# A change to a kernel

A Trainium2 kernel in Tile. Each change is traced through the code before it is run; then its result is given, and at the end why.

## The inputs

From the reference program:

~~~python
D_MODEL = 1024
BATCH = 1
SEQ = 512
DEPTH = 1
CHUNK = 64
GMLP_BLOCK = 128
GMLP_GROUPS = 4
GMLP_WIDTH = D_MODEL
GMLP_GROUP_DIM = GMLP_WIDTH // GMLP_GROUPS
SB_HEADS = 16
SB_HEAD_DIM = 64
SB_WIDTH = SB_HEADS * SB_HEAD_DIM
SB_QBLOCK = 128
D_FF = 2816
N_BRANCHES = 2
D_IN = 2 * GMLP_WIDTH + 3 * SB_WIDTH + N_BRANCHES * D_MODEL
EPS = 1e-6
HEAD_DIM = 64
N_SWA_HEADS = 8
N_SWA_KV = 2
WINDOW = 128
BLOCK = 128
N_DSA_HEADS = 4
N_IDX_HEADS = 4
IDX_DIM = 64
TOPK_MAX = 256
N_MEM_HEADS = 4
MEM_LEN = 256
N_BRANCH = 3
D_FF_2 = 4 * D_MODEL
ROPE_THETA = 10000.0
SWA_WIDTH = N_SWA_HEADS * HEAD_DIM
SWA_KV_WIDTH = N_SWA_KV * HEAD_DIM
DSA_WIDTH = N_DSA_HEADS * HEAD_DIM
MEM_WIDTH = N_MEM_HEADS * HEAD_DIM
IN_SPLITS = (SWA_WIDTH, SWA_KV_WIDTH, SWA_KV_WIDTH,
             DSA_WIDTH, HEAD_DIM, HEAD_DIM,
             N_IDX_HEADS * IDX_DIM, IDX_DIM, N_IDX_HEADS,
             MEM_WIDTH, N_BRANCH * D_MODEL)
D_IN_2 = sum(IN_SPLITS)
_drawn_inputs = setup_inputs
def setup_inputs(seed=0):
    out = dict(first_inputs(seed))
    for name, value in second_inputs(seed + 1).items():
        if name != "x":
            out[name + "_2"] = value
    return out
def setup_inputs(seed=0):
    import zlib
    import numpy as np
    out = dict(_drawn_inputs(seed))
    spreads = {}
    factors = {'b_gate': 4.069,
     'gmlp_ln_g': 3.45,
     'gmlp_ln_b': 3.111,
     'g_mix_2': 4.772,
     'b_gate_2': 28.043,
     'sinks_2': 64.0,
     'g_mem_2': 8.0,
     'g_mlp_2': 8.763,
     'g_final_2': 8.246}
    for name, (base, spread) in spreads.items():
        noise = np.random.default_rng([zlib.crc32(name.encode()), seed]).standard_normal(out[name].shape)
        drawn = base * np.exp(spread * noise) if base else spread * noise
        out[name] = __import__('jax').numpy.asarray(drawn.astype(out[name].dtype))
    for name, factor in factors.items():
        out[name] = (out[name] * factor).astype(out[name].dtype)
    return out
~~~

## The kernel

This version passes the check below. Parts that the changes do not touch are left out, as marked.

~~~python
import heapq
from contextlib import ExitStack
import numpy as np
import concourse.bass as bass
import concourse.tile as tile
from concourse import mybir
from concourse._compat import with_exitstack
F32 = mybir.dt.float32
F32R = mybir.dt.float32r
I32 = mybir.dt.int32
AF = mybir.ActivationFunctionType
ALU = mybir.AluOpType
AX = mybir.AxisListType
P = 128
T = 512
D = 1024
KC = D // P
NB = T // P
FF = 2816
FF2 = 4096
EPS = 1e-6
NEG = -1e30
GONE = -3e38
TOPK = 128
VECS = [
    ("ff1_norm", 8), ("mix_norm", 8), ("ff2_norm", 8), ("final_norm", 8), ("g_mix_2", 8),
    ("g_mem_2", 8), ("g_mlp_2", 8), ("g_final_2", 8), ("b_gate", 16), ("b_gate_2", 24),
    ("gmlp_ln_g", 8), ("gmlp_ln_b", 8),
]
VOFF = {}
_o = 0
for _n, _k in VECS:
    VOFF[_n] = _o
    _o += _k
NV = _o
C_ID, C_ONE, C_CAUS, C_FREQ, C_END = 0, 128, 256, 384, 385
R_ID, R_TRI, R_NEG, R_SB, R_ROT, R_SWA, R_CAUS, R_END = 0, 128, 256, 384, 512, 640, 896, 1024
def _constants():
# ... lines 39 to 45 left out
    cf[:, C_FREQ] = freq[i % 32]
    cr = np.zeros((P, R_END), np.float32)
    cr[:, R_ID:R_ID + P] = np.eye(P)
    cr[:, R_TRI:R_TRI + P] = np.where(i[:, None] >= i[None, :], -1.0, 0.0)
    cr[:, R_NEG:R_NEG + P] = -1.0
    cr[:, R_SB:R_SB + P] = np.where(i[:, None] >= i[None, :], NEG, 0.0)
    rot = np.zeros((P, P), np.float32)
    for m in range(P):
        if m % 64 < 32:
            rot[m + 32, m] = -1.0
        else:
            rot[m - 32, m] = 1.0
    cr[:, R_ROT:R_ROT + P] = rot
    s = np.arange(2 * P)
    dist = i[:, None] + P - s[None, :]
    cr[:, R_SWA:R_SWA + 2 * P] = np.where((dist >= 0) & (dist < P), 0.0, NEG)
    cr[:, R_CAUS:R_CAUS + P] = np.where(i[None, :] > i[:, None], NEG, 0.0)
    return cf, cr
@with_exitstack
def two_blocks_kernel(ctx: ExitStack, tc: tile.TileContext, a, out, dbg=None, NS=50, NT=14, WB=3, LAS=2, LAD=6, BK=(3, 3, 2),
                      LAT={}):
    nc = tc.nc
    V, S, G, PE = nc.vector, nc.scalar, nc.gpsimd, nc.tensor
    pool = ctx.enter_context(tc.tile_pool(name="sb", bufs=1))
    psum = ctx.enter_context(tc.tile_pool(name="ps", bufs=1, space=bass.MemoryType.PSUM))
    ctx.enter_context(tc.manual_schedule(engines={mybir.EngineType.PE}))
    count = [0]
    def nm(s):
        count[0] += 1
        return f"{s}{count[0]}"
    def slot(dt=F32):
        return pool.tile([P, T], dt, tag="slot", bufs=NS, name=nm("s"))
    def tmp(dt=F32):
        return pool.tile([P, T], dt, tag="tmp", bufs=NT, name=nm("t"))
    def small(n):
        return pool.tile([P, n], F32, tag="small", bufs=24, name=nm("c"))
    def bank(tag, bufs):
        return psum.tile([P, T], F32, tag=tag, bufs=bufs, name=nm(tag))
    def pj():
        return bank("pj", BK[0])
    def pz():
        return bank("z", BK[1])
    def pm():
        return bank("m", BK[2])
    def f(x):
        return x.bitcast(F32)
    table = {"load": None, "used": []}
    order = mybir.DependencyInfo(mybir.DependencyClass.NoSync, mybir.DependencyReason.DATA)
    def use_set(name):
        i = S.preload_act_table_set(name).ins
        for u in table["used"]:
            tc.add_manual_dep(i, u.name, order, reason="table")
        table["load"], table["used"] = i, [i]
    def act(*args, **kw):
        i = S.activation(*args, **kw).ins
        tc.add_manual_dep(i, table["load"].name, order, reason="table")
        table["used"].append(i)
    def split(src, dt_slot=slot, scale=None, n=T):
        h = dt_slot(F32R)
        l = dt_slot(F32R)
        split_to(h[:, :n], l[:, :n], src, scale)
        return h, l
    def split_to(h, l, src, scale=None):
        if scale is None:
            S.activation(h, src, AF.Copy)
            V.tensor_tensor(l, src, f(h), op=ALU.subtract)
        else:
            S.activation(h, src, AF.Copy, scale=scale)
            V.scalar_tensor_tensor(l, src, scale, f(h), op0=ALU.mult, op1=ALU.subtract)
    prog = []
    clk = [0.0]
    heap = []
    seq = [0]
    def later(fn, cost, delay):
        seq[0] += 1
        heapq.heappush(heap, (clk[0] + delay, seq[0], fn, cost))
    def emit_next():
        r, _, fn, cost = heapq.heappop(heap)
        clk[0] = max(clk[0], r)
        fn()
        clk[0] += cost
    def pump():
        while heap and heap[0][0] <= clk[0]:
            emit_next()
    def mmt(n):
        return max(n, 256) / 2400.0
    def blk(units, fn):
        prog.append((units, fn))
    def do(fn):
        def g(us):
            fn()
            return iter(())
        prog.append(([], g))
    def wait(pred):
        def fn():
            while not pred():
                emit_next()
        do(fn)
    def unit(name, k0, nk, c0, w=P, rk0=None, rnk=None, rc0=None, rw=None):
        rk0 = k0 if rk0 is None else rk0
        rnk = nk if rnk is None else rnk
        rc0 = c0 if rc0 is None else rc0
        rw = w if rw is None else rw
        return (name, k0, nk, c0, w, (name, rk0, rnk, rc0, rw))
    def pair_unit(name, k0, nk, i, base=0):
        return unit(name, k0, nk, base + i * P, rc0=base + (i // 2) * 256, rw=256)
    wap = {n: v[0] for n, v in a.items() if len(v.shape) == 3}
    raws = {}
    def load_raw(key):
        name, rk0, rnk, rc0, rw = key
        r = pool.tile([P, rnk, rw], F32, tag="raw", bufs=3, name=nm("raw"))
        nc.sync.dma_start(r, wap[name][rk0 * P:(rk0 + rnk) * P, rc0:rc0 + rw].rearrange("(k p) c -> p k c", p=P))
        raws[key] = r
    def split_unit(u):
        name, k0, nk, c0, w, key = u
        r = raws[key]
        src = r[:, k0 - key[1]:k0 - key[1] + nk, c0 - key[3]:c0 - key[3] + w]
        h = pool.tile([P, nk, w], F32R, tag="wh", bufs=WB, name=nm("wh"))
        l = pool.tile([P, nk, w], F32R, tag="wl", bufs=WB, name=nm("wl"))
        split_to(h, l, src)
        return h, l
    def run():
        flat = [u for us, _ in prog for u in us]
        done = {}
        st = {"s": 0, "d": 0, "b": 0}
        def ahead():
            while st["d"] < min(st["b"] + LAD, len(flat)):
                if flat[st["d"]][5] not in raws:
                    load_raw(flat[st["d"]][5])
                st["d"] += 1
            while st["s"] < min(st["b"] + LAS, len(flat)):
                done[st["s"]] = split_unit(flat[st["s"]])
                st["s"] += 1
        ahead_ref.append(ahead)
        for us, fn in prog:
            n = len(us)
            i0 = st["b"]
            if n:
                st["b"] += n
                ahead()
            for _ in fn([done.pop(i0 + i) for i in range(n)]):
                pump()
            pump()
        while heap:
            emit_next()
    ahead_ref = []
    def mm3(o, wh, wl, xh, xl, first, last, skip=False):
        PE.matmul(o, wh, xh, start=first, stop=False, skip_group_check=skip)
        PE.matmul(o, wh, xl, start=False, stop=False, skip_group_check=skip)
        PE.matmul(o, wl, xh, start=False, stop=last, skip_group_check=skip)
    def dense(o, units, xs, n=T):
        ks = [(u, k) for u in units for k in range(u[0].shape[1])]
        for i, ((wh, wl), k) in enumerate(ks):
            xh, xl = xs[i]
            mm3(o, wh[:, k, :], wl[:, k, :], xh, xl, i == 0, i == len(ks) - 1)
            clk[0] += 3 * mmt(n)
            yield
    cf = pool.tile([P, C_END], F32, name="cf")
    nc.sync.dma_start(cf, a["const_f"])
    vrows = pool.tile([P, P], F32, name="vrows")
    V.memset(vrows, 0.0)
    x_rows = a["x"][0].rearrange("(n p) d -> p n d", p=P)
    x_in = []
    def load_x(c):
        xc = slot()
        nc.sync.dma_start(xc.rearrange("p (n d) -> p n d", n=NB), x_rows[:, :, c * P:(c + 1) * P])
        x_in.append(xc)
    def load_vec(n, k):
        src = a[n]
        if len(src.shape) == 3:
            src = src.rearrange("a b c -> a (b c)")
        if len(src.shape) == 2:
            src = src.rearrange("a b -> (a b)")
        nc.gpsimd.dma_start(vrows[VOFF[n]:VOFF[n] + k, :], src.rearrange("(k p) -> k p", p=P))
    for n, k in VECS:
        load_vec(n, k)
    for c in range(KC):
        load_x(c)
    cr = pool.tile([P, R_END], F32R, name="cr")
    for i in range(0, R_END, T):
        c0 = tmp()
        nc.gpsimd.dma_start(c0, a["const_r"][:, i:i + T])
        V.tensor_copy(cr[:, i:i + T], c0)
    ident = cf[:, C_ID:C_ID + P]
    ones = cf[:, C_ONE:C_ONE + P]
    ident_r = cr[:, R_ID:R_ID + P]
    mhalf = pool.tile([P, 8], F32, name="mhalf")
    V.memset(mhalf, -0.5)
    cols = pool.tile([P, P], F32, name="cols")
    t = pm()
    PE.transpose(t[:, :P], vrows, ident)
    V.tensor_copy(cols, t[:, :P])
    def col(name, i):
        return cols[:, VOFF[name] + i:VOFF[name] + i + 1]
    fg = pool.tile([P, 8], F32, name="fg")
    V.tensor_tensor(fg, cols[:, VOFF["final_norm"]:VOFF["final_norm"] + 8],
                    cols[:, VOFF["g_mix_2"]:VOFF["g_mix_2"] + 8], op=ALU.mult)
    bh = pool.tile([P, 40], F32, name="bh")
    V.tensor_scalar(bh, cols[:, VOFF["b_gate"]:VOFF["b_gate"] + 40], 0.5, None, op0=ALU.mult)
    xT = [pool.tile([P, T], F32, tag="xT", bufs=8, name=f"xT{c}") for c in range(KC)]
    class Norm:
        def __init__(self):
            self.gx, self.ss, self.ss2, self.rb, self.todo = [], None, None, None, []
        def when(self, fn):
            if self.rb is None:
                self.todo.append(fn)
            else:
                fn()
        def ready(self, rb):
            self.rb = rb
            for fn in self.todo:
                fn()
            self.todo = []
    def norm_chunk(n, c, g, fin=None):
        h = slot(F32R)
        l = slot(F32R)
        S.activation(h, xT[c], AF.Copy, scale=g)
        V.scalar_tensor_tensor(l, xT[c], g, f(h), op0=ALU.mult, op1=ALU.subtract)
        n.gx.append((h, l))
        norm_sq(n, c, fin)
    def norm_sq(n, c, fin=None):
        sq = tmp()
        S.activation(sq, xT[c], AF.Square)
        if n.ss is None:
            n.ss = sq
        else:
            V.tensor_tensor(sq, n.ss, sq, op=ALU.add)
            n.ss = sq
        if fin is not None:
            sq = tmp()
            S.activation(sq, xT[c], AF.Square, scale=fin)
            if n.ss2 is None:
                n.ss2 = sq
            else:
                V.tensor_tensor(sq, n.ss2, sq, op=ALU.add)
                n.ss2 = sq
    def col_sums(ss):
        p = pm()
        for b in range(NB):
            PE.matmul(p[:, 2 * b:2 * b + 2], ss[:, b * P:(b + 1) * P], ones[:, :2], start=b == 0, stop=b == NB - 1,
                      skip_group_check=True)
        return p[:, :8].rearrange("p (b e) -> p b e", e=2)[:, :, 0]
    def diag(c4):
        dg = tmp()
        for b in range(NB):
            V.tensor_scalar(dg[:, b * P:(b + 1) * P], ident, c4[:, b:b + 1], None, op0=ALU.mult)
        return dg
    def bcast(dg):
        p = pm()
        PE.matmul(p, ones, dg, start=True, stop=True)
        rb = pool.tile([P, T], F32, tag="rb", bufs=2, name=nm("rb"))
        S.activation(rb, p, AF.Copy)
        return rb
    def rsqrt4(src, scale):
        ms = small(4)
        V.tensor_scalar(ms, src, scale, EPS, op0=ALU.mult, op1=ALU.add)
        r = small(4)
        G.tensor_tensor(r, ms, mhalf[:, :4], op=ALU.pow)
        return r
    def norm_finish(n):
        def sums():
            n.col = rsqrt4(col_sums(n.ss), 1.0 / D)
            dg = diag(n.col)
            later(lambda: n.ready(bcast(dg)), 0.9, 3.2)
        later(sums, 0.45, 2.8)
    n0 = Norm()
    def turn_x(c):
        p = pz()
        for b in range(NB):
            PE.transpose(p[:, b * P:(b + 1) * P], x_in[c][:, b * P:(b + 1) * P], ident)
        V.tensor_copy(xT[c], p)
        norm_chunk(n0, c, col("ff1_norm", c))
    for c in range(KC):
        do(lambda c=c: turn_x(c))
    do(lambda: norm_finish(n0))
    def ffn(n, wg, wu, wd, after):
        NF = FF // P
        hid = {}
        def up(fc):
            def fn(us):
                pg, pu = pj(), pj()
                yield from dense(pg, us[:1], n.gx)
                def gate_part():
                    g1 = tmp()
                    V.tensor_tensor(g1, pg, n.rb, op=ALU.mult)
                    act(g1, g1, AF.Silu)
                    hid[fc] = g1
                n.when(gate_part)
                yield from dense(pu, us[1:], n.gx)
                def up_part():
                    g1 = hid[fc]
                    u1 = tmp()
                    V.tensor_tensor(u1, pu, n.rb, op=ALU.mult)
                    V.tensor_tensor(u1, u1, g1, op=ALU.mult)
                    hid[fc] = split(u1)
                n.when(up_part)
            blk([pair_unit(wg, 0, KC, fc), pair_unit(wu, 0, KC, fc)], fn)
        def down(k0, nk, dc, last):
            def fn(us):
                p = pj()
                yield from dense(p, us, [hid[k0 + i] for i in range(nk)])
                V.scalar_tensor_tensor(xT[dc], p, 0.5, xT[dc], op0=ALU.mult, op1=ALU.add)
                if last:
                    after(dc)
            blk([pair_unit(wd, k0, nk, dc)], fn)
        parts(NF, up, down, 1)
    def parts(nf, up, down, ahead):
        done = 0
        for k0 in range(0, nf, 8):
            nk = min(8, nf - k0)
            while done < min(nf, k0 + nk + ahead):
                up(done)
                done += 1
            for dc in range(KC):
                down(k0, nk, dc, k0 + nk == nf)
    n1 = Norm()
    do(lambda: use_set("silu_and_others"))
    ffn(n0, "ff1_w_gate", "ff1_w_up", "ff1_w_down", lambda c: norm_chunk(n1, c, col("mix_norm", c)))
    do(lambda: norm_finish(n1))
    HP = 8
    qkv = {}
    yb = {}
    ybs = {}
    def proj(n, units, done):
        def fn(us):
            p = pj()
            yield from dense(p, us, n.gx)
            n.when(lambda: done(p))
        blk(units, fn)
    def scaled(n, p):
        s = tmp()
        V.tensor_tensor(s, p, n.rb, op=ALU.mult)
        return s
    def rows_from(s, put, n=T):
        def fn():
            p = pm()
            for b in range(n // P):
                PE.transpose(p[:, b * P:(b + 1) * P], s[:, b * P:(b + 1) * P], ident)
            put(split(p[:, :n], n=n))
        later(fn, 0.45, LAT.get("rows", 5.0))
    heads = {"have": 0, "next": 0, "busy": False, "done": 0}
    def head_start():
        h = heads["next"]
        if heads["busy"] or h >= 2 * heads["have"]:
            return
        heads["next"] += 1
        heads["busy"] = True
        sb_head(h)
    def pair_ready(j, v):
        qkv["v", j] = v
        heads["have"] = j + 1
        later(head_start, 2.2, 0.0)
    def sb_proj(j):
        base = 2 * D
        proj(n1, [pair_unit("w_in", 0, KC, j, base)],
             lambda p: qkv.update({("q", j): split(scaled(n1, p), scale=0.125)}))
        proj(n1, [pair_unit("w_in", 0, KC, j, base + D)], lambda p: qkv.update({("k", j): split(scaled(n1, p))}))
        proj(n1, [pair_unit("w_in", 0, KC, j, base + 2 * D)],
             lambda p: rows_from(scaled(n1, p), lambda v: pair_ready(j, v)))
    def sb_head(h):
        j, r0 = h // 2, 64 * (h % 2)
        qh, ql = qkv["q", j]
        kh, kl = qkv["k", j]
        vh, vl = qkv["v", j]
        rs = slice(r0, r0 + 64)
        banks = [(pz(), 384), (pz(), 384), (pz(), 512)]
        lay = {2: (0, 0, 256), 3: (0, 256, 128), 1: (1, 0, 384), 0: (2, 0, 512)}
        of = [(2, 3), (1,), (0,)]
        ls, ws = [], []
        for sb in (2, 3, 1, 0):
            bk, o, n = lay[sb]
# ... lines 417 to 422 left out
            PE.matmul(zo, kl[rs, ks], qh[rs, ts], start=False, stop=False, skip_group_check=True)
            PE.matmul(z[:, o:o + P], ident_r, cr[:, R_SB:R_SB + P], start=False, stop=sb != 2, skip_group_check=True)
        for z, n in banks:
            e = tmp()[:, :n]
# ... lines 427 to 431 left out
        def cums(i):
            z, zn = banks[i]
            for sb in of[i]:
                _, o, n = lay[sb]
                for jb in range(sb, NB):
                    jk, jo, jn = lay[jb]
                    w = cr[:, R_TRI:R_TRI + P] if jb == sb else cr[:, R_NEG:R_NEG + P]
                    zo = z[:, o + n - jn:o + n]
                    last = jb == NB - 1 and sb != 2
                    PE.matmul(zo, w, ls[jk][0][:, jo:jo + jn], start=False, stop=False, skip_group_check=True)
                    PE.matmul(zo, w, ls[jk][1][:, jo:jo + jn], start=False, stop=last, skip_group_check=True)
# ... lines 443 to 445 left out
            if i < 2:
                later(lambda: cums(i + 1), (0.75, 0.9)[i], LAT.get("cums", 2.3))
            else:
                def free():
                    heads["busy"] = False
                    head_start()
                later(free, 2.2 if h + 1 < 2 * heads["have"] else 0, LAT.get("free", 1.2))
                later(pv, 1.77, LAT.get("pv", 4.5))
        def pv():
            p = pm()
            for sb in range(NB):
                bk, o, n = lay[sb]
                vs = slice(sb * P, (sb + 1) * P)
                mm3(p[:, sb * P:], vh[:, vs], vl[:, vs], ws[bk][0][:, o:o + n], ws[bk][1][:, o:o + n], sb == 0, sb == NB - 1,
                    skip=True)
            if r0 == 0:
                yb[j] = slot()
            V.tensor_copy(yb[j][rs, :], p[rs, :])
            heads["done"] += 1
        later(lambda: cums(0), 0.86, LAT.get("c0", 6.0))
    do(lambda: use_set("natural_log_exp_and_others"))
    for j in range(HP):
        sb_proj(j)
    def gate(n, wname, base, i, bcol):
        th = {}
        def fn(us):
            p = pj()
            yield from dense(p, us, n.gx)
            s = slot()
            V.tensor_tensor(s, p, n.rb, op=ALU.mult)
            def tanh():
                act(s, s, AF.Tanh, bias=bcol, scale=0.5)
            if table["next"]:
                table["next"].append(tanh)
            else:
                tanh()
            th[0] = s
        blk([pair_unit(wname, 0, KC, i, base)], fn)
        return th
    merged = {}
    table["next"] = []
    def gates_begin():
        table["next"] = [lambda: use_set("gelu_and_others")]
    def gates_go():
        for fn in table["next"]:
            fn()
        table["next"] = []
    do(gates_begin)
    gb = [gate(n1, "w_in", 6 * D, dc, bh[:, 8 + dc:9 + dc]) for dc in range(KC)]
    wait(lambda: heads["done"] == 16)
    do(gates_go)
    do(lambda: ybs.update({j: split(yb.pop(j)) for j in range(HP)}))
    def branch_b(dc):
        def fn(us):
            p = pj()
            yield from dense(p, us, [ybs[j] for j in range(KC)])
            m = slot()
            V.scalar_tensor_tensor(m, gb[dc].pop(0), 1.0, p, op0=ALU.add, op1=ALU.mult)
            merged[dc] = m
        blk([pair_unit("w_branch_b", 0, KC, dc)], fn)
    for dc in range(KC):
        branch_b(dc)
    gm = {}
    def gm_const():
        ws = tmp()
        nc.sync.dma_start(ws.rearrange("p (g s) -> p g s", g=4), a["gmlp_w_s"][0].rearrange("g t s -> t g s"))
        V.memset(ws.rearrange("p (g s) -> p g s", g=4)[0:64, :, 64:P], 0.0)
        bs = tmp()
        nc.sync.dma_start(bs, a["gmlp_b_s"].rearrange("a g t -> a (g t)").to_broadcast([P, T]))
        def turn():
            p = pm()
            for g in range(4):
                PE.transpose(p[:, g * P:(g + 1) * P], ws[:, g * P:(g + 1) * P], ident)
            gm["w"] = split(p)
            later(sums, 0.45, 2.0)
        def sums():
            p = pm()
            PE.matmul(p, cr[:, R_NEG:R_NEG + P], gm["w"][0], start=True, stop=False)
            PE.matmul(p, cr[:, R_NEG:R_NEG + P], gm["w"][1], start=False, stop=True)
            rw = tmp()
            S.activation(rw, p, AF.Copy, scale=-1.0)
            r = [slot(), slot()]
            for c in range(KC):
                gs = slice((c // 2) * P, (c // 2 + 1) * P)
                V.scalar_tensor_tensor(r[c // 4][:, (c % 4) * P:(c % 4 + 1) * P], rw[:, gs], col("gmlp_ln_b", c), bs[:, gs],
                                       op0=ALU.mult, op1=ALU.add)
            gm["r"] = r
        later(turn, 0.45, 6.0)
    do(gm_const)
    ya = {}
    yas = {}
    uu = {}
    def gm_v(hf):
        st = {}
        def part(q):
            def fn(us):
                if q == 0:
                    st["p"] = [pz(), pz(), pz(), pm()]
                wh, wl = us[0]
                for b in range(NB):
                    ts = slice(b * P, (b + 1) * P)
                    for k in range(2):
                        xh, xl = n1.gx[2 * q + k]
                        o = st["p"][b]
                        first, last = q == 0 and k == 0, q == 3 and k == 1
                        PE.matmul(o, xh[:, ts], wh[:, k, :], start=first, stop=False)
                        PE.matmul(o, xl[:, ts], wh[:, k, :], start=False, stop=False)
                        PE.matmul(o, xh[:, ts], wl[:, k, :], start=False, stop=last)
                        clk[0] += 3 * mmt(T)
                        yield
                    if q == 3:
                        norm_v(b)
            blk([unit("w_in", 2 * q, 2, D + hf * T, w=T, rk0=4 * (q // 2), rnk=4)], fn)
        def norm_v(b):
            v = tmp()
            act(v, st["p"][b], AF.Gelu, scale=n1.col[:, b:b + 1])
            mv = small(4)
            for g in range(2):
# ... lines 564 to 576 left out
    def gm_u(c):
        def done(p):
            u = slot()
            V.tensor_tensor(u, p, n1.rb, op=ALU.mult)
            act(u, u, AF.Gelu)
            uu[c] = u
            if c % 4 == 3:
                for i in range(4):
                    later(lambda i=i: gm_mix(c - 3 + i), 1.3, 1.5 + 1.5 * i)
        proj(n1, [pair_unit("w_in", 0, KC, c)], done)
    def gm_mix(c):
        g, hf = c // 2, c // 4
        wh, wl = gm["w"]
        gs = slice(g * P, (g + 1) * P)
        p = pm()
        cs = slice((c % 4) * P, (c % 4 + 1) * P)
        for b in range(NB):
            vh, vl = gm["v", hf][b]
            mm3(p[:, b * P:(b + 1) * P], vh[:, cs], vl[:, cs], wh[:, gs], wl[:, gs], b == 0, b == NB - 1, skip=True)
        s = slot()
        V.scalar_tensor_tensor(
            s.rearrange("p (b t) -> p b t", b=NB), p.rearrange("p (b t) -> p b t", b=NB), col("gmlp_ln_g", c),
            gm["r"][c // 4].rearrange("p (c t) -> p c t", c=4)[:, c % 4:c % 4 + 1, :].to_broadcast([P, NB, P]),
            op0=ALU.mult, op1=ALU.add)
        V.tensor_tensor(s, s, uu.pop(c), op=ALU.mult)
# ... lines 602 to 605 left out
    for hf in range(2):
        gm_v(hf)
        for c in range(4 * hf, 4 * hf + 4):
            gm_u(c)
    ga = [gate(n1, "w_in", 5 * D, dc, bh[:, dc:dc + 1]) for dc in range(KC)]
    msp = {}
    wait(lambda: len(yas) == KC)
    def branch_a(dc):
        def fn(us):
            p = pj()
            yield from dense(p, us, [yas[c] for c in range(KC)])
            m = tmp()
            V.scalar_tensor_tensor(m, ga[dc].pop(0), 1.0, p, op0=ALU.add, op1=ALU.mult)
            V.tensor_tensor(m, m, merged.pop(dc), op=ALU.add)
            msp[dc] = split(m)
        blk([pair_unit("w_branch_a", 0, KC, dc)], fn)
    for dc in range(KC):
        branch_a(dc)
    def w_out(name, xs, after):
        def one(dc):
            def fn(us):
                p = pj()
                yield from dense(p, us, [xs[c] for c in range(KC)])
                V.scalar_tensor_tensor(xT[dc], p, 0.5, xT[dc], op0=ALU.mult, op1=ALU.add)
                after(dc)
            blk([pair_unit(name, 0, KC, dc)], fn)
        for dc in range(KC):
            one(dc)
# ... lines 634 to 636 left out
    def chain(stages, end=None):
        def go(i):
            if i == len(stages):
                if end:
                    end()
                return
            fn, cost, delay = stages[i]
            def one():
                fn()
                go(i + 1)
            later(one, cost, delay)
        go(0)
# ... lines 649 to 703 left out
        def turn(c2):
            h, l = slot(F32R), slot(F32R)
            for e in range(2):
                c = 2 * c2 + e
                p = pm()
                for b in range(2):
                    PE.transpose(p[:, b * P:(b + 1) * P], xs[b, c // 4][:, (c % 4) * P:(c % 4 + 1) * P], ident)
                es = slice(e * 256, (e + 1) * 256)
                split_to(h[:, es], l[:, es], p[:, :256], col("g_mem_2", c))
                mem["x"].append((h[:, es], l[:, es]))
        for c2 in range(4):
            later(lambda c2=c2: turn(c2), 0.43, 12.0 + 2.0 * c2)
    def mem_kv(i):
        def fn(us):
            p = pj()
            yield from dense(p[:, :256], us, mem["x"], n=256)
            if i < 2:
                mem["k", i] = split(p[:, :256], n=256)
            else:
                s = tmp()
                S.activation(s[:, :256], p[:, :256], AF.Copy)
                rows_from(s, lambda v: mem.update({("v", i - 2): v}), 256)
        blk([pair_unit("w_mem_kv_2", 0, KC, i)], fn)
# ... lines 727 to 744 left out
            def spread():
                rb = bcast(dg)
                rb1 = bcast(dg1)
                for k in ("sin", "cos"):
                    V.tensor_tensor(rope[k], rope[k], rb, op=ALU.mult)
                n3.ready(rb)
                for c in range(KC):
                    later(lambda c=c: V.scalar_tensor_tensor(xT[c], xT[c], col("final_norm", c), rb1, op0=ALU.mult,
                                                             op1=ALU.mult), 0, 10.0 + 2.0 * c)
# ... lines 754 to 763 left out
        def fn():
            q = pm()
            PE.matmul(q, cr[:, R_ROT:R_ROT + P], sh, start=True, stop=False)
            PE.matmul(q, cr[:, R_ROT:R_ROT + P], sl, start=False, stop=True)
            s = tmp()
            V.tensor_tensor(s, q, rope["sin"], op=ALU.mult)
            V.tensor_tensor(o, o, s, op=ALU.add)
            put(o)
        later(fn, 0.43, LAT.get("rot", 4.5))
    def twice(s, r0):
        h, l = slot(F32R), slot(F32R)
        rs = slice(r0, r0 + 64)
        for o in (0, 64):
            S.activation(h[o:o + 64, :], s[rs, :], AF.Copy)
        for o in (0, 64):
            V.tensor_tensor(l[o:o + 64, :], s[rs, :], f(h)[rs, :], op=ALU.subtract)
        return h, l
    W2 = "w_in_2"
    qk2 = {}
    def proj2(c0, done):
        proj(n3, [unit(W2, 0, KC, c0)], done)
    def soft_from(parts, n, mx, sink=None):
# ... lines 786 to 790 left out
        ps = []
# ... lines 792 to 808 left out
    def soft(parts, n, sink=None):
        mx = small(4)
        i = 0
        for v in parts:
            k = v.shape[1]
            V.tensor_reduce(mx[:, i:i + k], v, axis=AX.X, op=ALU.max)
            i += k
        return soft_from(parts, n, mx, sink)
    def probs_T(ps, c):
        p = pm()
        for i, pr in enumerate(ps):
            PE.transpose(p[:, i * P:(i + 1) * P], pr[:, c * P:(c + 1) * P], ident)
        return split(p, tmp)
    def scores(o, q, k, rs, ts, ks, first, last):
        (qh, ql), (kh, kl) = q, k
        PE.matmul(o, qh[rs, ts], kh[rs, ks], start=first, stop=False, skip_group_check=True)
        PE.matmul(o, qh[rs, ts], kl[rs, ks], start=False, stop=False, skip_group_check=True)
        PE.matmul(o, ql[rs, ts], kh[rs, ks], start=False, stop=last, skip_group_check=True)
    def hrows(h):
        return slice(64 * (h % 2), 64 * (h % 2) + 64)
    og = {}
    ogs = {}
    def og_done(key, nk):
        if dbg:
            for i in range(nk):
                dbg(f"o{key}{i}", og[key, i])
        for i in range(nk):
            ogs[key, i] = split(og.pop((key, i)))
# ... lines 837 to 841 left out
        def head(h):
            z = pz()
            scores(z[:, :nk], qk2["qi", h // 2], qk2["ki"], hrows(h), ts, slice(0, nk), True, True)
            w = qk2["wi"][:, 4 * tb + h:4 * tb + h + 1]
            r = tmp()[:, :nk]
            S.activation(r, z[:, :nk], AF.Relu)
            if h == 0:
                V.tensor_scalar(acc, r, w, None, op0=ALU.mult)
            else:
                V.scalar_tensor_tensor(acc, r, w, acc, op0=ALU.mult, op1=ALU.add)
            if h == 3:
                V.tensor_tensor(acc[:, tb * P:], acc[:, tb * P:], cf[:, C_CAUS:C_CAUS + P], op=ALU.add)
        def best(r):
            m8 = small(8)
            V.max(m8, acc)
            V.match_replace(out=acc, in_to_replace=m8, in_values=acc, imm_value=GONE)
            if r == TOPK // 8 - 1:
                V.tensor_scalar(acc, acc, 0.5 * GONE, NEG, op0=ALU.is_ge, op1=ALU.mult)
                sel[tb] = acc
        chain([(lambda h=h: head(h), 3 * mmt(nk), 1.2) for h in range(4)]
              + [(lambda r=r: best(r), 0.0, LAT.get("topk", 7.0)) for r in range(TOPK // 8)])
    def dsa_attn(tb, end):
# ... lines 864 to 869 left out
        def head(h):
# ... lines 871 to 873 left out
            if tb == 0:
                PE.matmul(z[:, :nk], ident_r, cr[:, R_CAUS:R_CAUS + P], start=False, stop=True, skip_group_check=True)
                S.activation(s[:, :nk], z[:, :nk], AF.Copy)
                V.tensor_reduce(mx[:, h:h + 1], s[:, :nk], axis=AX.X, op=ALU.max)
            else:
                V.tensor_tensor_reduce(s[:, :nk], z[:, :nk], sel[tb], op0=ALU.add, op1=ALU.max, scale=1.0, scalar=NEG,
                                       accum_out=mx[:, h:h + 1])
# ... lines 881 to 883 left out
        def turn(c):
            if c <= tb:
                pts[c] = probs_T(st["p"], c)
            if c >= 1:
                c -= 1
                if c == 0:
                    st["o"] = pm()
                vh, vl = qk2["vd"]
                vs = slice(c * P, (c + 1) * P)
                mm3(st["o"], vh[:, vs], vl[:, vs], pts[c][0], pts[c][1], c == 0, c == tb)
                pts.pop(c)
        def put():
            o = st["o"]
            if tb == 0:
                og["d", 0], og["d", 1] = slot(), slot()
            for h in range(4):
                rs = hrows(h)
                S.activation(og["d", h // 2][rs, ts], o[rs, h * P:(h + 1) * P], AF.Copy)
            end()
        chain([(lambda h=h: head(h), 3 * mmt(nk), 1.2) for h in range(4)]
              + [(lambda c=c: turn(c), 1.1, LAT.get("soft", 7.0) if c == 0 else 3.5) for c in range(tb + 2)], put)
    sk = {}
    def swa(n, kv, end):
# ... lines 907 to 912 left out
        def score():
            parts = []
            for e in range(2):
                z = pz()
                for i in range(2):
                    o = z[:, i * nk:(i + 1) * nk]
                    scores(o, qk2["qs", 2 * kv + i], qk2["ks", kv], hrows(e), ts, slice(s0, s0 + nk), i == 0, False)
                    PE.matmul(o, ident_r, cr[:, R_SWA + 2 * P - nk:R_SWA + 2 * P], start=False, stop=i == 1,
                              skip_group_check=True)
                parts.append(z[:, :2 * nk].rearrange("p (k n) -> p k n", k=2))
            st["p"] = soft(parts, nk, sink=sk[0][:, 4 * kv:4 * kv + 4])
        def turn():
            for c in range(nc_):
                pts[c] = probs_T(st["p"], c)
        def pv():
            o = pm()
            vh, vl = qk2["vs"]
            for c in range(nc_):
                vs = slice(s0 + c * P, s0 + (c + 1) * P)
                mm3(o, vh[:, vs], vl[:, vs], pts[c][0], pts[c][1], c == 0, c == nc_ - 1)
            if n == 0:
                og["s", 2 * kv], og["s", 2 * kv + 1] = slot(), slot()
            for g in range(4):
                e, i = g // 2, g % 2
                S.activation(og["s", 2 * kv + i][hrows(e), ts], o[64 * kv:64 * kv + 64, g * P:(g + 1) * P], AF.Copy)
            end()
        chain([(score, 1.72, 0.0), (turn, 0.43 * nc_, LAT.get("soft", 7.0)), (pv, 0.65 * nc_, 4.5)])
    def mem_attn(tb, end):
        ts = slice(tb * P, (tb + 1) * P)
        st = {}
        def score():
            parts = []
            for e in range(2):
                z = pz()
                for i in range(2):
                    scores(z[:, i * 256:(i + 1) * 256], qk2["qm", i], mem["k", i], hrows(e), ts, slice(0, 256), i == 0, i == 1)
                parts.append(z.rearrange("p (k n) -> p k n", k=2))
            st["p"] = soft(parts, 256)
        def turn():
            st["t"] = [probs_T(st["p"], c) for c in range(2)]
        def pv():
            o = pm()
            for c in range(2):
                ph, pl = st["t"][c]
                vs = slice(c * P, (c + 1) * P)
                for i in range(2):
                    vh, vl = mem["v", i]
                    oi, hi, li = (x.rearrange("p (e i t) -> p i e t", e=2, i=2)[:, i] for x in (o, ph, pl))
                    mm3(oi, vh[:, vs], vl[:, vs], hi, li, c == 0 and i == 0, c == 1 and i == 1, skip=True)
            if tb == 0:
                og["m", 0], og["m", 1] = slot(), slot()
            for g in range(4):
                e, i = g // 2, g % 2
                S.activation(og["m", i][hrows(e), ts], o[hrows(e), g * P:(g + 1) * P], AF.Copy)
            end()
        chain([(score, 1.29, 0.0), (turn, 0.86, LAT.get("soft", 7.0)), (pv, 1.29, 4.5)])
    def in_turn(jobs, gap, end=None):
        left = [len(jobs)]
        def one_done():
            left[0] -= 1
            if not left[0] and end:
                end()
        def go(i):
            jobs[i](one_done)
            if i + 1 < len(jobs):
                later(lambda: go(i + 1), 0, gap)
        go(0)
    def sinks():
        s8 = small(8)
        nc.sync.dma_start(s8, a["sinks_2"].to_broadcast([P, 8]))
        sk[0] = pool.tile([P, 8], F32, name="sk")
        for kv in range(2):
            for e in range(2):
                o = 4 * kv + 2 * e
                V.tensor_copy(sk[0][:, o:o + 2], s8[:, 4 * kv:4 * kv + 4].rearrange("p (i e) -> p e i", e=2)[:, e])
    do(sinks)
    def qi(i):
        proj2(1152 + i * P, lambda p: rotate(p, lambda o: qk2.update({("qi", i): split(o)})))
    def ki_wi():
        def done(p):
            s = scaled(n3, p)
            def turn():
                q = pm()
                for b in range(NB):
                    PE.transpose(q[:, b * P:(b + 1) * P], s[:, b * P:(b + 1) * P], ident)
                wi = pool.tile([P, 16], F32, name="wi")
                V.tensor_scalar(wi.rearrange("p (b h) -> p b h", b=NB), q.rearrange("p (b c) -> p b c", b=NB)[:, :, 64:68],
                                1.0 / 16, None, op0=ALU.mult)
                qk2["wi"] = wi
            later(turn, 0.43, 4.0)
            def put(o):
                qk2["ki"] = twice(o, 0)
                for i, tb in enumerate((3, 2, 1)):
                    later(lambda tb=tb: dsa_index(tb), 0, LAT.get("index", 6.0) + 7 * i)
            rotate(p, put)
        proj2(1408, done)
    def ks():
        def put(o):
            qk2["ks", 0] = twice(o, 0)
            qk2["ks", 1] = twice(o, 64)
        proj2(512, lambda p: rotate(p, put))
    def vs():
        proj2(640, lambda p: rows_from(scaled(n3, p), lambda v: qk2.update({"vs": v})))
    swas = []
    swa_at = [0]
    def swa_next():
        i = swa_at[0]
        if i < len(swas):
            swa_at[0] += 1
            swas[i](lambda: og_done("s", 4) if i == 2 * NB - 1 else None)
        if i < 2 * NB - 1:
            later(swa_next, 0, LAT.get("swa", 7.0))
    def qs(i):
        def put(o):
            qk2["qs", i] = split(o, scale=0.125)
            if i % 2:
                swas.extend(lambda e, n=n: swa(n, i // 2, e) for n in range(NB))
                if i == 1:
                    later(swa_next, 0, 5.0)
        proj2(i * P, lambda p: rotate(p, put))
    def kd_vd():
        def done(p):
            s = scaled(n3, p)
            v = tmp()
            V.tensor_copy(v[0:64, :], s[64:128, :])
            S.activation(v[64:128, :], s[64:128, :], AF.Copy)
            rows_from(v, lambda x: qk2.update({"vd": x}))
            rotate(p, lambda o: qk2.update({"kd": twice(o, 0)}))
        proj2(1024, done)
    def qd(i):
        def put(o):
            qk2["qd", i] = split(o, scale=0.125)
        proj2(768 + i * P, lambda p: rotate(p, put))
    def qm(i):
        def done(p):
            qk2["qm", i] = split(scaled(n3, p), scale=0.125)
            if i == 1:
                later(lambda: in_turn([lambda e, tb=tb: mem_attn(tb, e) for tb in range(NB)], LAT.get("mem", 6.0),
                                      lambda: og_done("m", 2)), 0, 5.0)
        proj2(1476 + i * P, done)
# ... lines 1053 to 1055 left out
    def dsa_go():
        tb = dsa["next"]
        if tb == NB:
            og_done("d", 2)
        elif tb == 0 or tb in sel:
            dsa["next"] += 1
            dsa_attn(tb, lambda: later(dsa_go, 0, 0.5))
        else:
            later(dsa_go, 0, 2.0)
    def gate2(gi, dc):
        return gate(n3, W2, 1732 + gi * D, dc, bh[:, 16 + gi * 8 + dc:17 + gi * 8 + dc])
    def branch(gi, key, nk, wname, dcs):
        first, last = key == "m", key == "d"
        wait(lambda: (key, nk - 1) in ogs)
        for dc in dcs:
            g = gate2(gi, dc)
            def fn(us, dc=dc, g=g):
                p = pj()
                yield from dense(p, us, [ogs[key, i] for i in range(nk)])
                m = slot() if first else tmp()
                V.scalar_tensor_tensor(m, g.pop(0), 1.0, p, op0=ALU.add, op1=ALU.mult)
                if not first:
                    V.tensor_tensor(m if last else mg[dc], m, mg[dc], op=ALU.add)
                else:
                    mg[dc] = m
                if last:
                    ms[dc] = split(m)
                    mg.pop(dc)
            blk([unit(wname, 0, nk, dc * P, rc0=(dc // 4) * T, rw=T)], fn)
        if dcs[-1] == KC - 1:
            do(lambda: [ogs.pop((key, i)) for i in range(nk)])
    qm(0)
    qm(1)
    qi(0)
    qi(1)
    ki_wi()
    ks()
    vs()
    qs(0)
    qs(1)
    branch(2, "m", 2, "w_proj_mem_2", range(4))
    qs(2)
    qs(3)
    branch(2, "m", 2, "w_proj_mem_2", range(4, 8))
    kd_vd()
    qd(0)
    qd(1)
    do(lambda: later(dsa_go, 0, 6.0))
    branch(0, "s", 4, "w_proj_swa_2", range(8))
    branch(1, "d", 2, "w_proj_dsa_2", range(8))
    n4 = Norm()
    w_out("w_out_2", ms, lambda c: norm_chunk(n4, c, col("g_mlp_2", c)))
    do(lambda: norm_finish(n4))
    n5 = Norm()
    hid2 = {}
    oT = {}
    def up2(fc):
        def fn(us):
            p = pj()
            yield from dense(p, us, n4.gx)
            def done():
                h = tmp()
                V.scalar_tensor_tensor(h, p, 0.0, n4.rb, op0=ALU.max, op1=ALU.mult)
                S.activation(h, h, AF.Square)
                hid2[fc] = split(h)
            n4.when(done)
        blk([pair_unit("w_mlp_in_2", 0, KC, fc)], fn)
    def down2(k0, nk, dc, last):
        def fn(us):
            p = pj()
            yield from dense(p, us, [hid2[k0 + i] for i in range(nk)])
            V.tensor_tensor(xT[dc], p, xT[dc], op=ALU.add)
            if last:
                s = tmp()
                S.activation(s, xT[dc], AF.Copy, scale=col("g_final_2", dc))
                norm_sq(n5, dc)
                later(lambda: turn_out(dc, s), 0.43, 2.0)
        blk([pair_unit("w_mlp_out_2", k0, nk, dc)], fn)
    def turn_out(c, s):
        p = pz()
        for b in range(NB):
            PE.transpose(p[:, b * P:(b + 1) * P], s[:, b * P:(b + 1) * P], ident)
        for b in range(NB):
            if c % 4 == 0:
                oT[b, c // 4] = slot()
            S.activation(oT[b, c // 4][:, (c % 4) * P:(c % 4 + 1) * P], p[:, b * P:(b + 1) * P], AF.Copy)
    def end():
        while heap:
            emit_next()
        r = rsqrt4(col_sums(n5.ss), 1.0 / D)
        for (b, hf), o in oT.items():
            V.tensor_scalar(o, o, r[:, b:b + 1], None, op0=ALU.mult)
            nc.sync.dma_start(out[0, b * P:(b + 1) * P, hf * T:(hf + 1) * T], o)
    parts(FF2 // P, up2, down2, 2)
    do(end)
    run()
_INS = [
    "x", "ff1_norm", "ff1_w_gate", "ff1_w_up", "ff1_w_down", "mix_norm", "w_in", "b_gate", "gmlp_ln_g", "gmlp_ln_b",
    "gmlp_w_s", "gmlp_b_s", "w_branch_a", "w_branch_b", "w_out", "ff2_norm", "ff2_w_gate", "ff2_w_up", "ff2_w_down",
    "final_norm", "mem_2", "positions_2", "g_mix_2", "w_in_2", "b_gate_2", "sinks_2", "g_mem_2", "w_mem_kv_2",
    "w_proj_swa_2", "w_proj_dsa_2", "w_proj_mem_2", "w_out_2", "g_mlp_2", "w_mlp_in_2", "w_mlp_out_2", "g_final_2",
]
def kernel(**inputs):
    import concourse.bacc as _bacc
    from concourse.bass_utils import run_bass_kernel_spmd as _run
    nc = _bacc.Bacc("TRN2", target_bir_lowering=False, num_devices=1)
    arrays, args = {}, {}
    def give(name, arr):
        arrays[f"in_{name}_dram"] = arr
        args[name] = nc.dram_tensor(f"in_{name}_dram", arr.shape, mybir.dt.from_np(arr.dtype), kind="ExternalInput").ap()
    for name in _INS:
        give(name, np.ascontiguousarray(inputs[name]))
    for name, arr in zip(("const_f", "const_r"), _constants()):
        give(name, arr)
    out = nc.dram_tensor("out_0_dram", (1, T, D), F32, kind="ExternalOutput").ap()
    with tile.TileContext(nc) as tc:
        two_blocks_kernel(tc, args, out)
    r = _run(nc, [arrays], core_ids=[0])
    return r.results[0]["out_0_dram"]
~~~

## The check

Each version is built for the chip and then run in the instruction-level simulator with its race detector on. The run must end, and the outputs must be finite and agree with the reference within bounds. A version can fail by a data race, a semaphore race, a deadlock, NaN or inf, wrong values, a read of memory that it has not written, or a refusal by the build. The simulator fills memory that was never written with NaN and refuses most reads of bytes that still belong to an earlier tile. Tile gives a tile its slot at its first write; tiles of one tag take their slots in the order in which the code first writes them, while other ready work may be reordered; a deadlock over slots is found when the kernel is built.

## Change 1, to the kernel above

~~~diff
--- before.py
+++ after.py
@@ -217,31 +217,46 @@
         if len(src.shape) == 2:
             src = src.rearrange("a b -> (a b)")
         nc.gpsimd.dma_start(vrows[VOFF[n]:VOFF[n] + k, :], src.rearrange("(k p) -> k p", p=P))
+    use_set("silu_and_others")
+    g_rows = pool.tile([P, P], F32, name="g_rows")
+    V.memset(g_rows, 0.0)
+    nc.sync.dma_start(g_rows[:KC, :], a["ff1_norm"].rearrange("a (k p) -> (a k) p", p=P))
+    first = [unit("ff1_w_gate", 0, KC, 0), unit("ff1_w_up", 0, KC, 0)]
+    load_x(0)
+    load_x(1)
+    load_raw(first[0][5])
+    load_x(2)
+    load_raw(first[1][5])
+    for c in range(3, KC):
+        load_x(c)
     for n, k in VECS:
         load_vec(n, k)
-    for c in range(KC):
-        load_x(c)
     cr = pool.tile([P, R_END], F32R, name="cr")
-    for i in range(0, R_END, T):
-        c0 = tmp()
-        nc.gpsimd.dma_start(c0, a["const_r"][:, i:i + T])
-        V.tensor_copy(cr[:, i:i + T], c0)
     ident = cf[:, C_ID:C_ID + P]
     ones = cf[:, C_ONE:C_ONE + P]
     ident_r = cr[:, R_ID:R_ID + P]
     mhalf = pool.tile([P, 8], F32, name="mhalf")
     V.memset(mhalf, -0.5)
     cols = pool.tile([P, P], F32, name="cols")
+    g_cols = pool.tile([P, KC], F32, name="g_cols")
+    fg = pool.tile([P, 8], F32, name="fg")
+    bh = pool.tile([P, 40], F32, name="bh")
     t = pm()
-    PE.transpose(t[:, :P], vrows, ident)
-    V.tensor_copy(cols, t[:, :P])
+    PE.transpose(t[:, :P], g_rows, ident)
+    V.tensor_copy(g_cols, t[:, :KC])
     def col(name, i):
         return cols[:, VOFF[name] + i:VOFF[name] + i + 1]
-    fg = pool.tile([P, 8], F32, name="fg")
-    V.tensor_tensor(fg, cols[:, VOFF["final_norm"]:VOFF["final_norm"] + 8],
-                    cols[:, VOFF["g_mix_2"]:VOFF["g_mix_2"] + 8], op=ALU.mult)
-    bh = pool.tile([P, 40], F32, name="bh")
-    V.tensor_scalar(bh, cols[:, VOFF["b_gate"]:VOFF["b_gate"] + 40], 0.5, None, op0=ALU.mult)
+    def vectors():
+        for i in range(0, R_END, T):
+            c0 = tmp()
+            nc.gpsimd.dma_start(c0, a["const_r"][:, i:i + T])
+            V.tensor_copy(cr[:, i:i + T], c0)
+        t = pm()
+        PE.transpose(t[:, :P], vrows, ident)
+        V.tensor_copy(cols, t[:, :P])
+        V.tensor_tensor(fg, cols[:, VOFF["final_norm"]:VOFF["final_norm"] + 8],
+                        cols[:, VOFF["g_mix_2"]:VOFF["g_mix_2"] + 8], op=ALU.mult)
+        V.tensor_scalar(bh, cols[:, VOFF["b_gate"]:VOFF["b_gate"] + 40], 0.5, None, op0=ALU.mult)
     xT = [pool.tile([P, T], F32, tag="xT", bufs=8, name=f"xT{c}") for c in range(KC)]
     class Norm:
         def __init__(self):
@@ -256,6 +271,10 @@
             for fn in self.todo:
                 fn()
             self.todo = []
+    def pj_for(n):
+        while n.rb is None and len(n.todo) == BK[0]:
+            emit_next()
+        return pj()
     def norm_chunk(n, c, g, fin=None):
         h = slot(F32R)
         l = slot(F32R)
@@ -313,25 +332,43 @@
         p = pz()
         for b in range(NB):
             PE.transpose(p[:, b * P:(b + 1) * P], x_in[c][:, b * P:(b + 1) * P], ident)
-        V.tensor_copy(xT[c], p)
-        norm_chunk(n0, c, col("ff1_norm", c))
-    for c in range(KC):
-        do(lambda c=c: turn_x(c))
-    do(lambda: norm_finish(n0))
+        if c % 2:
+            V.tensor_copy(xT[c], p)
+        else:
+            S.activation(xT[c], p, AF.Copy)
+        norm_chunk(n0, c, g_cols[:, c:c + 1])
     def ffn(n, wg, wu, wd, after):
         NF = FF // P
         hid = {}
         def up(fc):
             def fn(us):
-                pg, pu = pj(), pj()
-                yield from dense(pg, us[:1], n.gx)
+                pg = pj_for(n)
+                pu = None
+                if n is n0 and fc == 0:
+                    lag = 2
+                    pu = pj()
+                    for c in range(KC + lag):
+                        if c < KC:
+                            turn_x(c)
+                            clk[0] += 0.43
+                        if c >= lag:
+                            k = c - lag
+                            for o, (wh, wl) in ((pg, us[0]), (pu, us[1])):
+                                mm3(o, wh[:, k, :], wl[:, k, :], *n.gx[k], k == 0, k == KC - 1)
+                            clk[0] += 6 * mmt(T)
+                    norm_finish(n)
+                    later(vectors, 0.2, 30.0)
+                else:
+                    yield from dense(pg, us[:1], n.gx)
                 def gate_part():
                     g1 = tmp()
                     V.tensor_tensor(g1, pg, n.rb, op=ALU.mult)
                     act(g1, g1, AF.Silu)
                     hid[fc] = g1
                 n.when(gate_part)
-                yield from dense(pu, us[1:], n.gx)
+                if pu is None:
+                    pu = pj_for(n)
+                    yield from dense(pu, us[1:], n.gx)
                 def up_part():
                     g1 = hid[fc]
                     u1 = tmp()
@@ -339,7 +376,8 @@
                     V.tensor_tensor(u1, u1, g1, op=ALU.mult)
                     hid[fc] = split(u1)
                 n.when(up_part)
-            blk([pair_unit(wg, 0, KC, fc), pair_unit(wu, 0, KC, fc)], fn)
+            one = n is n0 and fc < 2
+            blk([unit(w, 0, KC, fc * P) if one else pair_unit(w, 0, KC, fc) for w in (wg, wu)], fn)
         def down(k0, nk, dc, last):
             def fn(us):
                 p = pj()
@@ -359,7 +397,6 @@
             for dc in range(KC):
                 down(k0, nk, dc, k0 + nk == nf)
     n1 = Norm()
-    do(lambda: use_set("silu_and_others"))
     ffn(n0, "ff1_w_gate", "ff1_w_up", "ff1_w_down", lambda c: norm_chunk(n1, c, col("mix_norm", c)))
     do(lambda: norm_finish(n1))
     HP = 8
@@ -368,7 +405,7 @@
     ybs = {}
     def proj(n, units, done):
         def fn(us):
-            p = pj()
+            p = pj_for(n)
             yield from dense(p, us, n.gx)
             n.when(lambda: done(p))
         blk(units, fn)
@@ -1111,7 +1148,7 @@
     oT = {}
     def up2(fc):
         def fn(us):
-            p = pj()
+            p = pj_for(n4)
             yield from dense(p, us, n4.gx)
             def done():
                 h = tmp()
~~~

### Trace

1. The diff, hunk by hunk.
- Prologue: `use_set("silu_and_others")` moves to the top. New `g_rows` [128,128] F32 gets a memset and a sync DMA into rows 0..7. Two `load_raw` calls (tag "raw", 3 slots) go among the `load_x` calls. The `load_vec` DMAs move after them. New `g_cols` [128,8] comes from a transpose in an "m" bank. The writes of `cr`, `cols`, `fg`, `bh` move into `vectors()`.
- `pj_for(n)`: emits heap entries while `n.rb` is None and three callbacks are queued, then calls `pj()`.
- `turn_x`: even chunks are copied by ScalarE; the gain is `g_cols[:, c:c+1]`. The `do` calls for turns and `norm_finish(n0)` vanish.
- `up(0)` of the first ffn: turns x inline, interleaves banks `pg` and `pu`, calls `norm_finish`, schedules `vectors` 30.0 later. fc 0 and 1 use 128-wide units.
- The later `use_set` is removed. `proj` and `up2` use `pj_for`.

2. Names at trace time. `unit`, `load_raw`, `wap`, `use_set`, `load_x` and `load_vec` all stand above the new lines. `n0 = Norm()` stays above `turn_x`. The top-level name `first` is shadowed only by parameters and locals (`mm3`, `gm_v`, `scores`, `branch`). `fn` in `up` remains a generator, since it still contains `yield from`; for fc 0 it simply never yields. Nothing is undefined.

3. `g_rows`. `V.memset(g_rows, 0.0)` covers all 128 rows, then the DMA writes `g_rows[:KC, :]` from `"a (k p) -> (a k) p"`. Row k holds gains k*128..k*128+127. `PE.transpose(t[:, :P], g_rows, ident)` puts gain k*128+p at t[p,k], and `t[:, :KC]` is copied: eight columns, the same values that `cols` gave. The pattern needs `ff1_norm` to be 2-D. `DEPTH = 1`, and parameters such as `a["gmlp_w_s"][0]` carry a leading layer axis, so (1,1024) is expected; `load_vec` would accept other ranks, so this is a small leftover doubt.

4. Does anything read `cr`, `cols`, `fg` or `bh` before `vectors` is emitted? In fc 0, `turn_x` uses `ident` (from `cf`) and `g_cols`. `col_sums` uses `ones`, `diag` uses `ident`, `bcast` uses `ones`, and `rsqrt4` uses `mhalf`, which keeps its memset. None touches the four tiles. `vectors` becomes due at about clk(fc 0 end)+30. One further `up` costs 16*3*512/2400 = 10.24, so it is pumped around fc 3 or 4. The first printed read is `col("mix_norm", c)` in `after(dc)`, reached only with `k0 + nk == nf`, after all 22 ups. The `gate` calls slice `bh` while the program list is being built, but the `act` that reads it is emitted far later. Left-out lines (`mem_load`, `rope_tables`) are defined after the first ffn and cannot be inspected; the visible `mem` turn goes through `later`. The first write precedes the first read in emission order, so Tile records the dependence.

5. Weight units. For fc 0: `unit(w,0,8,0)` has key (w,0,8,0,128), exactly the key preloaded, so `ahead` skips the load. For fc 1 the key is (w,0,8,128,128), and the src slice is `c0 - key[3]` = 0, width 128. For fc 2, `pair_unit` gives rc0=256, rw=256, offset 0; fc 3 shares that raw at offset 128. No column is missed or repeated.

6. Raw slots. At b=2, d runs to 8: units 2 and 3 load raws 3 and 4, units 4 and 5 load raws 5 and 6, and units 6 and 7 reuse those. Six tiles pass through three slots. Raw 4 needs the split of unit 0, raw 5 that of unit 1, raw 6 that of unit 2. Those splits need only their own raw and the first three wh/wl slots, so all the loads proceed. The pair raws are released after units 6 and 7, as in the steady state.

7. Suspicion: a slot cycle. `ahead` at b=2 also emits the split of unit 3, the fourth "wh" tile with WB=3. It waits for the last matmul of unit 0, which now depends on `norm_chunk` activations emitted after that split, on the same ScalarE. If ScalarE kept code order this would be a cycle. However, tiles of one tag keep their order, while `h`, `l` and `xT` carry tags "slot" and "xT" and need nothing from that split, so this ready work may go ahead of the blocked split. The passing code already relies on it: with fc 1, the split of unit 5 is emitted before the `gate_part` work that frees the bank of `pu`, and it waits for unit 2. `manual_schedule` fixes TensorE alone. The cycle does not form.

8. TensorE order in fc 0. Trips c=0,1: transposes only. c=2: turn chunk 2, then k=0 into `pg` and `pu`. c=7: turn 7, matmuls k=5. c=8,9: k=6,7, with last true at k=7. "z" has 3 banks; the turn of chunk 3 waits for the evacuation of chunk 0, which depends on no later matmul. `pg` and `pu` are separate whole banks, and the Trainium skill states that `first_mm` clears bits only within the output's own bank, so the interleaved groups and the transposes into "z" do not disturb each other. The argument order `*n.gx[k], k == 0, k == KC - 1` matches `mm3`.

9. "pj" banks. After fc 0, `todo` has 2 entries and 2 banks are held. fc 1: length 2, so the third bank is taken; `gate_part` brings the count to 3 unless already ready. The next `pj_for` emits until `rb` is set: `sums` (+2.8), then `bcast` (+3.2), both before `vectors` at 30. `ready` runs gate 0, up 0, gate 1 in order, freeing the first two banks before the new matmul. The heap is non-empty because `norm_finish` precedes it. Callers run outside heap callbacks, so there is no re-entry. For n1 and n4 the same count holds, one entry per bank, so the equality test cannot be jumped. The finish of n3 is partly left out; the visible `spread` calls `n3.ready`.

10. tmp, slot and "m" use. `x_in` 8 + gx 16 = 24 slots, below 50. Each square tmp is retired by the next add. `c0` takes two tmps in turn, each fed by its own DMA. The "m" order is gain transpose, `col_sums`, `bcast`, `vectors`, each evacuated by ScalarE or VectorE without needing a later "m" bank.

11. ScalarE. `S.activation(xT[c], p, AF.Copy)` is a legal PSUM read with an fp32 write to SBUF. The Trainium skill says copy is filler in every table set; Square was already run under this set by the later norms. The early load has an empty `used` list, and `act` Silu still depends on it. The next `use_set` depends on all used ones.

12. Space. Printed tiles, bytes per partition: slot 102400, tmp 28672, raw 24576, wh+wl 24576, xT 16384, rb 4096, small 768, cr 4096, cf 1540 and small tiles about 1350, near 208460. The addition is 512+32 = 544, giving about 209000 against about 212800. Left-out lines might allocate more, which leaves an unresolved margin of roughly 4 KB.

13. Weighing. No fault follows from the printed lines. The riskiest new access is the deferred write of `cols` and `cr`; the test `k0 + nk == nf` closes it by placing the first read many microseconds of emission later. The residual risks are space and the inline turn's slot dependence. The forecast is a pass.

Verdict before the run: it passes the check (chance of passing: 85 in 100).

### Result

The version passed the check.

## Why change 1 passed

A near version deadlocked:

~~~text
DeadlockException: Deadlock detected!
Tile raw59_300 (needed by I-301, InstDMACopy from kernel.py::157) is waiting for a slot of tag 'raw' of pool 'sb' (bufs=3); all of that tag's slots are held by raw14_125, raw15_127, raw58_298.
Tile pj65_311 (needed by I-350, InstMatmult from kernel.py::193) is waiting for a slot of tag 'pj' of pool 'ps' (bufs=3); all of that tag's slots are held by pj24_145, pj25_146, pj64_310.
Tile wh80_398 (needed by I-400, InstActivation from kernel.py::110) is waiting for a slot of tag 'wh' of pool 'sb' (bufs=3); all of that tag's slots are held by wh22_141, wh60_302, wh62_306.
[cut]
~~~

From that version to this one:

~~~diff
--- before.py
+++ after.py
@@ -272,4 +272,8 @@
                 fn()
             self.todo = []
+    def pj_for(n):
+        while n.rb is None and len(n.todo) == BK[0]:
+            emit_next()
+        return pj()
     def norm_chunk(n, c, g, fin=None):
         h = slot(F32R)
@@ -339,7 +343,9 @@
         def up(fc):
             def fn(us):
-                pg, pu = pj(), pj()
+                pg = pj_for(n)
+                pu = None
                 if n is n0 and fc == 0:
                     lag = 2
+                    pu = pj()
                     for c in range(KC + lag):
                         if c < KC:
@@ -361,5 +367,6 @@
                     hid[fc] = g1
                 n.when(gate_part)
-                if not (n is n0 and fc == 0):
+                if pu is None:
+                    pu = pj_for(n)
                     yield from dense(pu, us[1:], n.gx)
                 def up_part():
@@ -399,5 +406,5 @@
     def proj(n, units, done):
         def fn(us):
-            p = pj()
+            p = pj_for(n)
             yield from dense(p, us, n.gx)
             n.when(lambda: done(p))
@@ -1142,5 +1149,5 @@
     def up2(fc):
         def fn(us):
-            p = pj()
+            p = pj_for(n4)
             yield from dense(p, us, n4.gx)
             def done():
~~~

The tightest place is `pu` of fc 1. Fc 0 holds two "pj" banks and `pg` of fc 1 takes the third; these are freed only through `n.rb`, which `bcast` sets. TensorE keeps emission order (`manual_schedule`), so `bcast` must be emitted before the fourth bank's first matmul.

Counted from the end of fc 0, `sums` is due at 2.8 and emitted at 3.2, between `pg` matmuls. `bcast` is then due at 6.4, but `pg` ends at about 5.57. `pu = pj_for(n)` finds `n.rb is None and len(n.todo) == BK[0]` and calls `emit_next()`. That emits `bcast`, and `ready` runs gate 0, up 0 and gate 1. `bcast` uses an "m" bank, so it waits on none of this.

The near version had `pg, pu = pj(), pj()`, and nothing forced the heap, so `bcast`, due at 6.4, came behind the first matmuls of `pu`. Its message fits: pj65 waits while pj24, pj25 (fc 0) and pj64 (likely `pg` of fc 1) hold the tag. The wh and raw waits likely follow from it, wh22 being fc 1's up weight.

The kernel before the change kept the plain `pj()` calls safely: `norm_finish(n0)` preceded the ffn, so `bcast` fell inside fc 0. The rule comes from code and message.

On a chip. No chip run of this version is shown, and a pass in the simulator leaves that open.

The trace in hindsight. The forecast was right. Step 9 decided it, counting banks against queued callbacks.

Step 9, "emits until `rb` is set: `sums` (+2.8), then `bcast`": `sums` is already emitted by `pump` during fc 1's `pg`; only `bcast` is forced.

Step 7, "emitted before the `gate_part` work that frees the bank of `pu`": in the passing kernel `bcast`, and with it gate 0, is emitted inside fc 0 at about 6.85, before the split of unit 5. The order named there holds only after the change.

The sums of step 12 recount: 208996 of about 212800 bytes. The pass settles its doubt about unseen allocations, step 3's rank of `ff1_norm`, and step 4's reliance on left-out `mem_load` and `rope_tables`.

To carry over. When a norm's finish is moved later among matmuls in manual TensorE order, count the PSUM banks held by callbacks awaiting it. Check that its broadcast matmul is emitted before the first matmul needing one bank more than the tag has.
